# A change to a kernel

A Trainium2 kernel in raw Bass. Each change is traced through the code before it is run; then its result is given, and at the end why.

## The inputs

From the reference program:

~~~python
D_MODEL = 1024
BATCH = 1
SEQ = 512
DEPTH = 2
CHUNK = 64
MIX_WIDTH = D_MODEL
ATT_HEADS = 8
ATT_HEAD_DIM = 64
ATT_WIDTH = ATT_HEADS * ATT_HEAD_DIM
LEFT_CHUNKS = 8
BAND = (LEFT_CHUNKS + 1) * CHUNK
REL_CLIP = 256
RET_HEADS = 4
RET_HEAD_DIM = 128
RET_WIDTH = RET_HEADS * RET_HEAD_DIM
SPLIT_WIDTHS = (ATT_WIDTH, ATT_WIDTH, ATT_WIDTH, ATT_WIDTH,
                RET_WIDTH, RET_WIDTH, RET_WIDTH, RET_WIDTH)
IN_WIDTH = sum(SPLIT_WIDTHS)
EPS = 1e-6
ROPE_BASE = 10000.0
NEG_INF = -1e30
DEPTH_2 = 1
D_MIX = D_MODEL
N_MIXERS = 4
GROUP_W = D_MIX // N_MIXERS
HEAD_DIM = 64
N_HEADS_GROUP = GROUP_W // HEAD_DIM
QK_SCALE = HEAD_DIM ** -0.5
POOL_WINDOWS = (2, 4, 8, 16)
POOL_CH = GROUP_W // len(POOL_WINDOWS)
MAX_WINDOW = 16
RWKV_DECAY_LORA = 64
RWKV_A_LORA = 64
RWKV_GATE_LORA = 128
RWKV_COLS = 3 * GROUP_W + RWKV_DECAY_LORA + RWKV_A_LORA + RWKV_GATE_LORA
RWKV_GN_EPS = 64e-5
GLA_GATE_LORA = 16
GLA_GATE_TAU = 16.0
GLA_COLS = 4 * GROUP_W + GLA_GATE_LORA
def setup_inputs(seed=0):
    out = dict(first_inputs(seed))
    for name, value in second_inputs(seed + 1).items():
        if name != "x":
            out[name + "_2"] = value
    return out
def setup_inputs(seed=0):
    import zlib
    import numpy as np
    out = dict(_drawn_inputs(seed))
    spreads = {}
    factors = {'rel_bias': 6.771,
     'pool_b_2': 8.0,
     'rwkv_w2_2': 2.879,
     'rwkv_k_k_2': 15.825,
     'rwkv_ln_w_2': 2.683,
     'rwkv_ln_b_2': 29.314}
    for name, (base, spread) in spreads.items():
        noise = np.random.default_rng([zlib.crc32(name.encode()), seed]).standard_normal(out[name].shape)
        drawn = base * np.exp(spread * noise) if base else spread * noise
        out[name] = __import__('jax').numpy.asarray(drawn.astype(out[name].dtype))
    for name, factor in factors.items():
        out[name] = (out[name] * factor).astype(out[name].dtype)
    return out
~~~

## The kernel

This version passes the check below. Parts that the changes do not touch are left out, as marked.

~~~python
import math
from contextlib import ExitStack
import concourse.bass as bass
import numpy as np
from concourse import mybir
F32 = mybir.dt.float32
F32R = mybir.dt.float32r
I32 = mybir.dt.int32
ALU = mybir.AluOpType
ACT = mybir.ActivationFunctionType
AX_X = mybir.AxisListType.X
P = 128
SEQ = 512
D = 1024
KT = D // P
TT = SEQ // P
CHUNK = 64
CLIP = 256
ATT_HEADS, ATT_DIM = 8, 64
RET_HEADS, RET_DIM = 4, 128
EPS = 1e-6
GN_EPS = 64e-5
NEG_INF = -1e30
D_FF = 2816
FT = D_FF // P
G = 256
UNIT = 1024
RAW = 4
SPLIT = 3
BANKS = 8
LEVELS = (64, 32, 16, 8, 4, 2, 1)
HALF_E = math.exp(-0.5)
ROUND = 12582912.0
COLS = {}
# ... lines 35 to 39 left out
N_COLS = sum(n for _, n in COLS.values())
SHARED = {"ident": (0, 128), "inv_freq": (128, 64)}
N_SHARED = 192
MIXER = {"same_head": (0, 128), "before": (128, 128), "upto": (256, 128), "pairs": (384, 7 * 128),
         "pairs_ts": (384 + 896, 128), "restart": (1408, 512), "inv_count": (1920, 1024)}
N_MIXER = 1920
class Queue:
    def __init__(self, sem, chained=False):
        self.sem, self.count, self.steps, self.waited = sem, 0, [], {}
        self.chained = chained
    def wait(self, *tokens):
        for token in tokens:
            if token is None:
                continue
            sem, value = token
            if value > self.waited.get(sem, 0):
                self.waited[sem] = value
                self.steps.append(lambda eng, s=sem, v=value: eng.wait_ge(s, v))
    def do(self, emit, *tokens):
        self.wait(*tokens)
        if self.chained:
            self.wait(self.now())
        self.count += 1
        self.steps.append(lambda eng: emit(eng).then_inc(self.sem, 1))
        return (self.sem, self.count)
    def quiet(self, emit, *tokens):
        self.wait(*tokens)
        self.steps.append(emit)
    def dma(self, emit, sem, value, *tokens):
        self.wait(*tokens)
        self.steps.append(lambda eng: emit(eng).then_inc(sem, 16))
        return (sem, value)
    def now(self):
        return (self.sem, self.count) if self.count else None
    def run(self, eng):
        for step in self.steps:
            step(eng)
def unit_order(t):
    order = []
# ... lines 79 to 82 left out
    def feed_forward(which):
        units = [t["w_ffn_in"][which, f] for f in range(2 * FT)]
        return units + [t["w_ffn_out"][which, f][:, a:min(a + UNIT, D_FF)]
                        for f in range(KT) for a in range(0, D_FF, UNIT)]
    def mixer_tiles(*tiles):
        return [t["w_mix_f"][f] for f in tiles]
    def mixer_group(g):
        return [t["w_mix_tok"][g, u] for u in range(4)]
# ... lines 91 to 99 left out
def build(nc, t):
    with ExitStack() as ctx:
        def sbuf(name, shape, dt=F32):
            return ctx.enter_context(nc.sbuf_tensor(f"sb_{name}", shape, dt))
        def sem(name):
            return ctx.enter_context(nc.semaphore(name))
        pe, dve, act, pool, sp = (Queue(sem(f"done_{n}"), n in ("dve", "act", "pool")) for n in ("pe", "dve", "act", "pool", "sp"))
        class Region:
            def __init__(self, at, end):
                self.at, self.end = -(-at // 32) * 32, end
            def room(self, name, *shape, dt=F32):
                names[name] = names.get(name, 0) + 1
                size = -(-int(np.prod(shape)) * 4 // 32) * 32
                assert self.at + size <= self.end, (name, self.at + size, self.end)
                h = nc.alloc_sbuf_tensor_at(f"sb_{name}_{names[name]}", [P, *shape], dt, offset=self.at)
                self.at += size
                return h[(slice(None),) * (1 + len(shape))]
        names = {}
        stay = Region(nc.sbuf_base, nc.sbuf_usable_end // 32 * 32)
# ... lines 119 to 123 left out
        shared = stay.room("shared", N_SHARED)
        ones = stay.room("ones", P)
        square = stay.room("square", 2, SEQ)
        square_sum = stay.room("square_sum", SEQ)
        inv_rms = stay.room("inv_rms", SEQ)
        inv_rms_t = stay.room("inv_rms_t", TT)
        small = stay.room("small", 256)
        positions = stay.room("positions", TT, dt=I32)
        rotary_at = stay.at
        cos2, sin2 = stay.room("cos2", TT, P), stay.room("sin2", TT, P)
        xg_at = stay.at // 32 * 32
        xg = Region(xg_at, stay.end)
        xg_high, xg_low = xg.room("xg_high", KT, SEQ, dt=F32R), xg.room("xg_low", KT, SEQ, dt=F32R)
        phase_at = xg.at
        banks = [ctx.enter_context(nc.psum_tensor(f"bank{i}", [P, 512], F32)) for i in range(BANKS)]
        def col(name, i, rows=slice(0, P)):
            at = COLS[name][0] + i
            return cols[rows, at:at + 1]
        ident = shared[:, 0:128]
        bank_free = [[] for _ in range(BANKS)]
        turn = [0]
        held = set()
        def take():
            while True:
                i = turn[0] % BANKS
                turn[0] += 1
                if i not in held:
                    return i
        def psum_group(i, out, pairs, *tokens):
            pe.wait(*bank_free[i])
            pe.wait(*tokens)
            for n, (lhsT, rhs) in enumerate(pairs):
                first, last = n == 0, n == len(pairs) - 1
                emit = (lambda e, o=out, l=lhsT, r=rhs, f=first, z=last:
                        e.matmul(o, l, r, start=f, stop=z))
                if last:
                    return pe.do(emit)
                pe.quiet(emit)
        def transposes(i, blocks, *tokens):
            pe.wait(*bank_free[i])
            pe.wait(*tokens)
            for n, (out, in_) in enumerate(blocks):
                emit = lambda e, o=out, a=in_: e.transpose(o, a, ident)
                if n == len(blocks) - 1:
                    return pe.do(emit)
                pe.quiet(emit)
        raw_sem = [sem(f"weights_{i}") for i in range(RAW)]
        raw_free = [None] * RAW
        split_free = [None] * SPLIT
        order = unit_order(t)
        loaded, parts, used = [], [], [0]
        def load_unit():
            n = len(loaded)
            dram, slot = order[n], n % RAW
            dst = raw[:, slot, 0:dram.shape[-1]]
            loaded.append((dst, sp.dma(lambda e: e.dma_start(dst, dram), raw_sem[slot],
                                       16 * (n // RAW + 1), raw_free[slot])))
        def split_unit():
            n = len(parts)
            src, token = loaded[n]
            width, slot = src.shape[-1], n % SPLIT
            high, low = w_high[:, slot, 0:width], w_low[:, slot, 0:width]
            rounded = copy_act(high, src, token, split_free[slot])
            raw_free[n % RAW] = tt(dve, low, src, high.bitcast(F32), ALU.subtract, rounded)
            parts.append((high, low, raw_free[n % RAW]))
            if len(loaded) < len(order):
                load_unit()
        def next_unit():
            n = used[0]
            used[0] += 1
            while len(parts) < min(n + SPLIT, len(order)):
                split_unit()
            return n % SPLIT, parts[n]
        def three_passes(out, w, v, first, last):
            for n, (a, b) in enumerate(((w[0], v[0]), (w[0], v[1]), (w[1], v[0]))):
                yield (lambda e, a=a, b=b, f=(first and n == 0), z=(last and n == 2):
                       e.matmul(out, a, b, start=f, stop=z))
        def run_products(slot, emits):
            for emit in emits[:-1]:
                pe.quiet(emit)
            split_free[slot] = pe.do(emits[-1])
            return split_free[slot]
        def feature_major(n_units, k_tiles, rhs, *tokens):
            i, k = take(), 0
            pe.wait(*bank_free[i])
            pe.wait(*tokens)
            for _ in range(n_units):
                slot, (high, low, ready) = next_unit()
                pe.wait(ready)
                n_tiles = high.shape[-1] // P
                for j in range(n_tiles):
                    c = slice(j * P, (j + 1) * P)
                    *v, made = rhs(k)
                    pe.wait(made)
                    passes = list(three_passes(banks[i][:, :], (high[:, c], low[:, c]), v, k == 0,
                                               k == k_tiles - 1))
# ... lines 220 to 225 left out
        def token_major(pieces):
            out = [take() for _ in range(TT)]
            held.update(out)
            for i in out:
                pe.wait(*bank_free[i])
            pe.wait(xg_made[-1])
            for u in range(KT // 2):
                slot, (high, low, ready) = next_unit()
                pe.wait(ready)
                emits = []
                for j in range(2):
                    k, c = 2 * u + j, slice(j * 512, (j + 1) * 512)
                    for tile, i in enumerate(out):
                        r = slice(tile * P, (tile + 1) * P)
                        emits += three_passes(banks[i][:, :], (xg_high[:, k, r], xg_low[:, k, r]),
                                              (high[:, c], low[:, c]), k == 0, k == KT - 1)
                n = len(emits) // pieces
                for piece in range(pieces - 1):
                    for emit in emits[piece * n:(piece + 1) * n]:
# ... lines 245 to 253 left out
        def xg_tile(k):
            return xg_high[:, k, :], xg_low[:, k, :], xg_made[k]
        def fence():
            ends = [q.now() for q in (pe, dve, act, pool)]
            for q in (dve, act, pool):
                q.wait(*ends)
        def phase():
            fence()
            return Region(phase_at, stay.end)
        def copy_act(out, in_, *tokens, func=ACT.Identity, scale=1.0, bias=0.0, accum=None):
            return act.do(lambda e: e.activation(out, in_, func, bias=bias, scale=scale,
                                                 accum_out=accum), *tokens)
        def tt(q, out, a, b, op, *tokens):
            return q.do(lambda e: e.tensor_tensor(out, a, b, op), *tokens)
        def ts(q, out, a, s1, s2, op0, op1, *tokens):
            return q.do(lambda e: e.tensor_scalar(out, a, s1, s2, op0, op1), *tokens)
        def stt(out, a, s, b, op0, op1, *tokens):
            return dve.do(lambda e: e.scalar_tensor_tensor(out=out, in0=a, scalar=s, in1=b, op0=op0,
                                                           op1=op1), *tokens)
        def recip(out, in_, *tokens):
            return dve.do(lambda e: e.reciprocal(out, in_), *tokens)
        def split_from_bank(high, low, i, *tokens):
            src = banks[i][:, :]
            if len(high.shape) == 3:
                src = src.rearrange("p (f c) -> p f c", c=P)
            rounded = copy_act(high, src, *tokens)
            bank_free[i] = [tt(dve, low, src, high.bitcast(F32), ALU.subtract, rounded)]
            return bank_free[i][0]
        cols_sem, fixed_sem = sem("cols_load"), sem("fixed_loads")
        cols_in = sp.dma(lambda e: e.dma_start(cols, t["cols"]), cols_sem, 16)
        load_unit()
        x_loaded = []
        for f in range(KT):
            x_sem = sem(f"x_load_{f}")
            x_loaded.append(act.dma(lambda e, f=f: e.dma_start(x[:, f, :], t["xT"][:, f, :]), x_sem, 16))
        for out, src in ((shared, t["shared"]), (positions, t["positions"])):
            pool.dma(lambda e, o=out, s=src: e.dma_start(o, s), fixed_sem, 0)
        fixed_in = (fixed_sem, 32)
        load_unit()
        sp.wait(x_loaded[KT // 2])
        for _ in range(RAW - 2):
            load_unit()
        ones_set = dve.do(lambda e: e.memset(ones[:, :], 1.0))
        for q in (dve, act):
            q.wait(cols_in)
        pe.wait(ones_set)
        square_free = [None, None]
        summed = [None, None]
        def square_in(f, *tokens):
            if f == 0:
                summed[0] = copy_act(square_sum, x[:, f, :], *tokens, summed[1], func=ACT.Square)
            else:
                squared = copy_act(square[:, f % 2, :], x[:, f, :], *tokens, square_free[f % 2],
                                   func=ACT.Square)
                square_free[f % 2] = summed[0] = tt(pool, square_sum, square_sum, square[:, f % 2, :],
                                                    ALU.add, squared, summed[0])
        def finish_norm():
            b = take()
            for tile in range(TT):
                summed[1] = psum_group(b, banks[b][:, tile:tile + 1],
                                       [(square_sum[:, tile * P:(tile + 1) * P], ones[:, 0:1])], summed[0])
            root = copy_act(inv_rms_t, banks[b][:, 0:TT], summed[1], dve.now(), func=ACT.Sqrt,
                            scale=1.0 / D, bias=EPS)
            bank_free[b] = [root]
            side = recip(inv_rms_t, inv_rms_t, root)
            diagonal = square[:, 0, :].rearrange("p (a b) -> p a b", b=P)
            spread = tt(dve, diagonal, ident.unsqueeze(1).to_broadcast([P, TT, P]),
                        inv_rms_t.unsqueeze(2).to_broadcast([P, TT, P]), ALU.mult, *square_free)
            i = take()
            square_free[0] = psum_group(i, banks[i][:, :], [(ones, square[:, 0, :])], spread)
            done = copy_act(inv_rms, banks[i][:, :], square_free[0])
            bank_free[i] = [done]
            return done, side
        def gained(f, gain, *tokens):
            high = copy_act(xg_high[:, f, :], x[:, f, :], *tokens, scale=col(gain, f))
            xg_made[f] = stt(xg_low[:, f, :], x[:, f, :], col(gain, f), xg_high[:, f, :].bitcast(F32),
                             ALU.mult, ALU.subtract, high)
        def norm_of_stream(gain, ready):
            for f in range(KT):
                gained(f, gain, ready(f), pe_used_xg[0])
            for f in range(KT):
                square_in(f)
        def apply_norm(gain, write, rms_done):
            for f in range(KT):
                write(f, stt(x[:, f, :], x[:, f, :], col(gain, f), inv_rms, ALU.mult, ALU.mult,
                             rms_done))
        def output_product(n_units, rhs, k_tiles, factor, next_gain, *tokens):
            for f in range(KT):
                i, done = feature_major(n_units, k_tiles, rhs, *tokens)
                added = stt(x[:, f, :], banks[i][:, :], factor, x[:, f, :], ALU.mult, ALU.add, done)
                bank_free[i] = [added]
                if next_gain:
                    gained(f, next_gain, added, pe_used_xg[0])
                square_in(f, added)
        pe_used_xg = [None]
        strip_sem, decay_sem = [sem(f"strips_{i}") for i in range(2)], sem("decays")
        split_unit()
        norm_of_stream("gain0", lambda f: x_loaded[f])
        pos_f = small[:, 0:TT]
        TWO_PI = 2 * math.pi
        part1 = 6.28125
        part2 = round((TWO_PI - part1) * 2 ** 21) / 2 ** 21
        part3 = TWO_PI - part1 - part2
        for q in (pe, dve, act, pool):
            q.wait(fixed_in)
        ready = dve.do(lambda e: e.tensor_copy(pos_f, positions[:, :]))
        first = Region(phase_at, stay.end)
        angle, turns = first.room("angle", TT, 64), first.room("turns", TT, 64)
        for tile in range(TT):
            made = ts(dve, angle[:, tile, :], shared[:, 128:192], pos_f[:, tile:tile + 1], None,
                      ALU.mult, ALU.bypass, ready)
        made = ts(dve, turns, angle, 1.0 / TWO_PI, ROUND, ALU.mult, ALU.add, made)
        made = ts(dve, turns, turns, ROUND, None, ALU.subtract, ALU.bypass, made)
        for part in (part1, part2, part3):
            made = stt(angle, turns, -part, angle, ALU.mult, ALU.add, made)
        made = ts(dve, angle, angle, math.pi * (1 - 1e-7), -math.pi * (1 - 1e-7), ALU.min, ALU.max, made)
        sin_plus = copy_act(sin2[:, :, 64:128], angle, made, func=ACT.Sin)
        sin_minus = copy_act(sin2[:, :, 0:64], angle, func=ACT.Sin, scale=-1.0)
        absolute = copy_act(turns, angle, made, func=ACT.Abs)
        cos_a = copy_act(cos2[:, :, 0:64], turns, absolute, func=ACT.Sin, scale=-1.0, bias=math.pi / 2)
        rotary = copy_act(cos2[:, :, 64:128], turns, absolute, func=ACT.Sin, scale=-1.0,
                          bias=math.pi / 2)
        def layer(n, next_gain):
            region = phase()
            tok = {name: region.room(name, TT, 512) for name in ("av", "ag", "rq", "rk", "rv", "rg")}
            att_at = region.at
            att2 = region.room("att", 2, 1280)
            prob = Region(att_at, region.at).room("prob", 4, SEQ)
            rot = region.room("rot", 3, SEQ)
            decays = region.room("decays", RET_HEADS, SEQ)
            y_at = region.at
            qT = region.room("qT", 4, SEQ)
            kT = region.room("kT", 4, SEQ)
            strips = region.room("strips", 4, SEQ)
            probT = region.room("probT", 2, SEQ)
            decays_in = pool.dma(lambda e: e.dma_start(decays, t["decays"]), decay_sem, 16 * (n + 1))
            def load_strips(half, *tokens):
                loaded = pool.dma(lambda e: e.dma_start(strips, t["strips"][n, half]),
                                  strip_sem[half], 16 * (n + 1), *tokens)
                return pool.do(lambda e: e.memset(strips[0:64, :, 448:512], NEG_INF), loaded)
            strips_in = [load_strips(0), None]
            rms_done = side = None
            qk_done = None
            for f in range(8):
                i, done = feature_major(1, KT, xg_tile)
                if f == 0:
                    rms_done, side = finish_norm()
                out = qT[:, f, :] if f < 4 else kT[:, f - 4, :]
                qk_done = stt(out, banks[i][:, :], ATT_DIM ** -0.5 if f < 4 else 1.0, inv_rms,
                              ALU.mult, ALU.mult, done, rms_done)
                bank_free[i] = [qk_done]
            landed = {}
            def group_steps(names, pieces):
                for name in names:
                    yield from token_major(pieces)
                    out, done = token_major_result
                    for tile, i in enumerate(out):
                        landed[name] = copy_act(tok[name][:, tile, :], banks[i][:, :], done, side,
                                                func=ACT.Silu if name in ("ag", "rg") else ACT.Identity,
                                                scale=inv_rms_t[:, tile:tile + 1])
                        bank_free[i] = [landed[name]]
                    pe_used_xg[0] = pe.now()
                    yield
            turned, rot_free = {}, [None]
            def rotate(name, tile):
                src = tok[name][:, tile, :].rearrange("p (h d) -> p h d", d=P)
                a, b, r = (rot[:, s, :].rearrange("p (h d) -> p h d", d=P) for s in range(3))
                c = cos2[:, tile, :].unsqueeze(1).to_broadcast([P, 4, P])
                s_lo = sin2[:, tile, 0:64].unsqueeze(1).to_broadcast([P, 4, 64])
                s_hi = sin2[:, tile, 64:128].unsqueeze(1).to_broadcast([P, 4, 64])
                tt(dve, a, src, c, ALU.mult, landed[name], rotary)
                tt(dve, b[:, :, 0:64], src[:, :, 64:128], s_lo, ALU.mult)
                tt(dve, b[:, :, 64:128], src[:, :, 0:64], s_hi, ALU.mult)
                return tt(dve, r, a, b, ALU.add, rot_free[0])
            def turn_rotated(name, tile, rotated):
                i = take()
                rot_free[0] = transposes(
                    i, [(banks[i][:, h * P:(h + 1) * P], rot[:, 2, h * P:(h + 1) * P])
                        for h in range(4)], rotated)
                turned[name] = copy_act(tok[name][:, tile, :], banks[i][:, :], rot_free[0])
                bank_free[i] = [turned[name]]
            for _ in group_steps(("rq",), 1):
                pass
            for name, before in (("rk", "rq"), ("av", "rk")):
                steps = group_steps((name,), 1)
                for tile in range(TT):
                    rotated = rotate(before, tile)
                    next(steps)
                    turn_rotated(before, tile, rotated)
                for _ in steps:
                    pass
            for _ in group_steps(("ag",), 1):
                pass
            filler = group_steps(("rv", "rg"), 4)
            steps = [(h, q) for h in range(ATT_HEADS) for q in range(TT)]
            state = {}
            def scores(h, q):
                r = slice(64 * (h % 2), 64 * (h % 2) + 64)
                i = take()
                keys = (q + 1) * P
                done = psum_group(i, banks[i][:, 0:keys],
                                  [(qT[r, h // 2, q * P:(q + 1) * P], kT[r, h // 2, 0:keys])], qk_done)
                if (h, q) == (4, 0):
# ... lines 457 to 461 left out
                before = state.get(prev(h, q, 4))
                s["biased"] = dve.do(lambda e: e.tensor_tensor_reduce(
                    out=s["p"], in0=banks[i][:, 0:keys], in1=strips[:, h % 4, 512 - keys:512],
                    scale=1.0, scalar=-3e38, op0=ALU.add, op1=ALU.max,
                    accum_out=small[:, stat:stat + 1]), done, strips_in[h // 4],
                    before and before["turned"])
                bank_free[i] = [s["biased"]]
                minus = ts(dve, small[:, stat + 1:stat + 2], small[:, stat:stat + 1], -1.0, None,
                           ALU.mult, ALU.bypass, s["biased"])
                s["exp"] = copy_act(s["p"], s["p"], minus, func=ACT.Exp,
                                    bias=small[:, stat + 1:stat + 2], accum=small[:, stat + 2:stat + 3])
            def prev(h, q, n):
                k = h * TT + q - n
                return (k // TT, k % TT)
            def turn_probs(h, q):
# ... lines 477 to 483 left out
                s["probT"] = copy_act(s["buf"][:, 0:(q + 1) * P], banks[i][:, 0:(q + 1) * P],
                                      s["turned"], before and before["used"])
                bank_free[i] = [s["probT"]]
                s["inv"] = recip(small[:, s["stat"] + 3:s["stat"] + 4],
                                 small[:, s["stat"] + 2:s["stat"] + 3], s["exp"])
            def values(h, q):
                s = state[(h, q)]
                i = take()
                s["used"] = psum_group(i, banks[i][:, 0:ATT_DIM],
                                       [(s["buf"][:, k * P:(k + 1) * P],
                                         tok["av"][:, k, h * ATT_DIM:(h + 1) * ATT_DIM])
                                        for k in range(q + 1)], s["probT"], landed["av"])
                gate = tok["ag"][:, q, h * ATT_DIM:(h + 1) * ATT_DIM]
                s["out"] = stt(gate, banks[i][:, 0:ATT_DIM], small[:, s["stat"] + 3:s["stat"] + 4], gate,
                               ALU.mult, ALU.mult, s["used"], s["inv"], landed["ag"])
                bank_free[i] = [s["out"]]
            for n_step in range(len(steps) + 3):
                if n_step < len(steps):
                    scores(*steps[n_step])
                next(filler, None)
                if n_step >= 3:
                    values(*steps[n_step - 3])
                if 2 <= n_step < len(steps) + 2:
                    turn_probs(*steps[n_step - 2])
            for _ in filler:
# ... lines 509 to 513 left out
            def ret_scores(h):
                att = att2[:, h % 2, :]
                for j in range(TT):
                    width = (TT - j) * P
                    i = take()
                    kh = tok["rk"][:, j, h * P:(h + 1) * P]
                    qh = tok["rq"][:, j:TT, h * P:(h + 1) * P]
                    done = psum_group(i, banks[i][:, 0:width].rearrange("p (a b) -> p a b", b=P),
                                      [(kh, qh)], turned["rk"], turned["rq"])
                    weighted[h] = tt(dve, att[:, offs[j]:offs[j] + width], banks[i][:, 0:width],
                                     decays[:, h, 0:width], ALU.mult, done, decays_in, att_free[h % 2])
                    bank_free[i] = [weighted[h]]
            def ret_values(h):
# ... lines 527 to 529 left out
                for q in range(TT):
                    done = psum_group(i, banks[i][:, q * P:(q + 1) * P],
                                      [(att[:, offs[j] + (q - j) * P:offs[j] + (q - j + 1) * P],
                                        tok["rv"][:, j, h * P:(h + 1) * P]) for j in range(q + 1)],
                                      weighted[h], landed["rv"])
                att_free[h % 2] = done
                stat = 32 + 12 * h
                ss, root, inv = (small[:, stat + 4 * k:stat + 4 * k + 4] for k in range(3))
                for q in range(TT):
                    summed = copy_act(rot[:, 0, q * P:(q + 1) * P], banks[i][:, q * P:(q + 1) * P],
                                      done, rot_free[0], func=ACT.Square, accum=ss[:, q:q + 1])
                rooted = copy_act(root, ss, summed, func=ACT.Sqrt, scale=1.0 / RET_DIM, bias=EPS)
                inverted = recip(inv, root, rooted)
                for q in range(TT):
                    gate = tok["rg"][:, q, h * P:(h + 1) * P]
                    out = stt(gate, banks[i][:, q * P:(q + 1) * P], inv[:, q:q + 1], gate, ALU.mult,
                              ALU.mult, inverted, landed["rg"])
                bank_free[i] = [out]
                held.discard(i)
                return out
            over = Region(y_at, stay.end)
            y_high, y_low = (over.room(part, KT, SEQ, dt=F32R) for part in ("y_high", "y_low"))
            def turn_output(half, name, tile, made):
                i = take()
                done = transposes(i, [(banks[i][:, f * P:(f + 1) * P],
                                       tok[name][:, tile, f * P:(f + 1) * P]) for f in range(4)], made)
                part = (slice(None), slice(4 * half, 4 * half + 4), slice(tile * P, (tile + 1) * P))
                return split_from_bank(y_high[part], y_low[part], i, done)
            for h in range(RET_HEADS + 1):
                if h < RET_HEADS:
                    ret_scores(h)
                    turn_output(0, "ag", h, att_out)
                if h:
                    ret_out = ret_values(h - 1)
            for tile in range(TT):
                y_done = turn_output(1, "rg", tile, ret_out)
            output_product(1, lambda k: (y_high[:, k, :], y_low[:, k, :], y_done), KT, 1.0, next_gain)
        layer(0, "gain1")
        layer(1, None)
        rms_done, _ = finish_norm()
        made = {}
        apply_norm("final_gain", lambda f, token: made.__setitem__(f, token), rms_done)
        norm_of_stream("norm_ffn1", lambda f: made[f])
        def feed_forward(which, next_gain):
            region = phase()
            h_high, h_low = (region.room(part, FT, SEQ, dt=F32R) for part in ("h_high", "h_low"))
            gate = region.room("gate", 2, SEQ)
            up = region.room("up", 2, SEQ)
            h_made = []
            rms_done = None
            for f in range(FT):
                b = f % 2
                ig, gate_done = feature_major(1, KT, xg_tile)
                if f == 0:
                    rms_done, _ = finish_norm()
                iu, up_done = feature_major(1, KT, xg_tile)
                gated = tt(dve, gate[:, b, :], banks[ig][:, :], inv_rms, ALU.mult, gate_done, rms_done)
                bank_free[ig] = [gated]
                silu = copy_act(gate[:, b, :], gate[:, b, :], gated, func=ACT.Silu)
                upped = tt(dve, up[:, b, :], banks[iu][:, :], inv_rms, ALU.mult, up_done)
                bank_free[iu] = [upped]
                product = tt(dve, up[:, b, :], gate[:, b, :], up[:, b, :], ALU.mult, silu, upped)
                rounded = copy_act(h_high[:, f, :], up[:, b, :], product)
                h_made.append(tt(dve, h_low[:, f, :], up[:, b, :], h_high[:, f, :].bitcast(F32),
                                 ALU.subtract, rounded))
            pe_used_xg[0] = pe.now()
            output_product(3, lambda k: (h_high[:, k, :], h_low[:, k, :], h_made[k]), FT, 0.5, next_gain)
        def over_tiles(ap, n=TT):
            return ap.unsqueeze(1).to_broadcast([P, n, ap.shape[-1]])
        def mixers():
# ... lines 600 to 609 left out
            loads = [(mixer, t["mixer"]), (rows, t["rows"]), (lora, t["lora"]),
                     (gla_w2[0:16, :], t["gla_w2"]), (pool_w, t["pool_w"])]
            for out, src in loads:
                pool.dma(lambda e, o=out, s=src: e.dma_start(o, s), mixer_sem, 0)
            mixer_in = (mixer_sem, 16 * len(loads))
            def table(name):
                at, n = MIXER[name]
                return mixer[:, at:at + n]
# ... lines 618 to 630 left out
            def projected():
                i, done = feature_major(1, KT, xg_tile)
                if not norms:
                    norms.extend(finish_norm())
                return i, done
            region = Region(near_at, stay.end)
            pad = 16
            p_in, s2, s4 = (region.room(n, 2, SEQ + pad) for n in ("p_in", "s2", "s4"))
# ... lines 639 to 657 left out
            def pool_outputs():
                for f in range(2):
                    for r in (slice(0, 64), slice(64, 128)):
                        i = take()
                        done = psum_group(i, banks[i][r, :], [(pool_w[r, f, :], window[r, f, :])], pooled)
                        bank_free[i] = [ts(dve, y_pool[r, f, :], banks[i][r, :], col("pool_b", f, r),
                                           col("pool_scale", f, r), ALU.add, ALU.mult, done)]
            def to_token(y, f, y_tile, *tokens):
                i = take()
                done = transposes(i, [(banks[i][:, tile * P:(tile + 1) * P],
                                       y[:, tile, f * P:(f + 1) * P]) for tile in range(TT)], *tokens)
                return split_from_bank(y_high[:, y_tile, :], y_low[:, y_tile, :], i, done)
            def head_tile(h):
                return slice(64 * (h % 2), 64 * (h % 2) + 64), h // 2
            tiles4 = lambda ap: ap.rearrange("p (a b) -> p a b", b=P)
            flat = lambda ap: ap.rearrange("p a b -> p (a b)")
            def halves(ap, m, right, dims="p (n c) -> p n c"):
                v = ap.rearrange(dims, c=2 * m) if "t" not in dims else ap.rearrange(dims, t=TT, c=2 * m)
                at = slice(m, 2 * m) if right else slice(0, m)
                return v[:, :, at] if len(v.shape) == 3 else v[:, :, :, at]
            def pairs(m):
                n = LEVELS.index(m)
                return table("pairs")[:, n * P:(n + 1) * P]
            def pair_mask(m):
                v = halves(pairs(m), m, True)
                return v.unsqueeze(1).to_broadcast([P, TT, v.shape[1], m])
# ... lines 684 to 794 left out
            def value_steps(name, func):
                yield from token_major(1)
                out, done = token_major_result
                v2 = operands[name][3]
                for tile, i in enumerate(out):
                    s = inv_rms_t[:, tile:tile + 1]
                    copy_act(v2[:, tile, 0:G], banks[i][:, 0:G], done, norms[1], scale=s)
                    v_done[name] = copy_act(v2[:, tile, G:], banks[i][:, G:], func=func, scale=s)
                    bank_free[i] = [v_done[name]]
                yield
# ... lines 805 to 829 left out
            for q in (pe, dve, act, pool):
                q.wait(mixer_in)
            pool_outputs()
            copy_act(flat(low), flat(low), got, func=ACT.Ln)
# ... lines 834 to 863 left out
            def fill_hgrn(n):
                next(values_h if n < 4 else others if n < 9 else values_g)
# ... lines 866 to 873 left out
            def rwkv_steps():
                for f in range(8):
                    i, done = projected()
                    s = shifted[:, f % 2, :]
                    scaled = tt(dve, s, banks[i][:, :], inv_rms, ALU.mult, done, act.now())
                    bank_free[i] = [scaled]
                    own = copy_act(mixed[:, f, :], s, scaled, kept, scale=keep[:, f:f + 1])
                    mix[0] = stt(mixed[:, f, 1:], s[:, 0:SEQ - 1], col("rwkv_mu", f), mixed[:, f, 1:],
                                 ALU.mult, ALU.add, own)
                    yield
# ... lines 884 to 1001 left out
            XT, AT, X = (region.room(n, 4, TT * P) for n in ("XT", "AT", "X"))
# ... lines 1003 to 1006 left out
            def gram(h, left, right, *tokens):
                r, f = slice(64 * (h % 2), 64 * (h % 2) + 64), h // 2
                i = take()
                for tile in range(TT):
                    c = slice(tile * P, (tile + 1) * P)
                    done = psum_group(i, banks[i][:, c], [(left[r, f, c], right[r, f, c])], scaled)
                return i, done
            def masked(out, h, left, right, mask, *tokens):
                i, done = gram(h, left, right)
                made = tt(dve, tiles4(out), tiles4(banks[i][:, :]), over_tiles(mask), ALU.mult, done,
                          *tokens)
                bank_free[i] = [made]
                return made
            def per_tile(left, right, *tokens, out=lambda b, tile: b[:, tile * P:(tile + 1) * P]):
                i = take()
                for tile in range(TT):
                    done = psum_group(i, out(banks[i], tile), [(left(tile), right(tile))], *tokens)
                return i, done
            def tile_of(ap):
                return lambda tile: ap[:, tile * P:(tile + 1) * P]
            cols64 = lambda b, tile: b[:, tile * 64:(tile + 1) * 64]
            HEADS = range(4)
            x_done, xt_done, ct_free = {}, {}, [None, None]
            below = {}
            def next_below(m, h):
                below[h] = tt(pool, tiles4(CT[:, h % 2, :]), tiles4(AT[:, h, :]), over_tiles(pairs(m)),
                              ALU.mult, xt_done[h], ct_free[h % 2])
# ... lines 1034 to 1064 left out
                def update(ap, right, i, done, m=m):
                    part = halves(ap, m, right)
                    bank_free[i] = [tt(dve, part, part, banks[i][:, 0:256].rearrange(
                        "p (n c) -> p n c", c=m), ALU.subtract, done)]
                    return bank_free[i][0]
                def product(h):
                    i, done = per_tile(tile_of(CT[:, h % 2, :]), tile_of(X[:, h, :]), below[h], x_done[h])
                    ct_free[h % 2] = done
                    p_done[h] = copy_act(Pm[:, h, :], banks[i][:, :], done)
                    bank_free[i] = [p_done[h]]
                    if h < 2:
                        next_below(m, h + 2)
                    elif m < 32:
                        next_below(2 * m, h - 2)
                def updates(h):
                    if m < 32:
                        i, done = per_tile(tile_of(XT[:, h, :]), half_of(Pm[:, h, :], False), p_done[h],
                                           xt_done[h], out=compact)
                        x_done[h] = update(X[:, h, :], False, i, done)
                    i, done = per_tile(tile_of(Pm[:, h, :]), half_of(XT[:, h, :], True), p_done[h],
                                       xt_done[h], out=compact)
                    xt_done[h] = update(XT[:, h, :], True, i, done)
# ... lines 1087 to 1129 left out
            def output_parts():
                for f in range(KT):
                    i = take()
                    held.add(i)
                    pe.wait(*bank_free[i], y_done)
                    slot, (high, low, ready) = next_unit()
                    pe.wait(ready)
                    emits = []
                    for k in range(6):
# ... lines 1139 to 1149 left out
            U = kkE.rearrange("p a b -> p (a b)").rearrange("p (a b) -> p a b", b=G)
# ... lines 1151 to 1184 left out
            for c in range(n_chunks):
# ... lines 1186 to 1198 left out
                if c % 2 == 0:
                    o_bank = take()
                    held.add(o_bank)
                    pe.wait(*bank_free[o_bank])
                for f in range(2):
                    emit = (lambda e, o=banks[o_bank][r, f * P:(f + 1) * P],
# ... lines 1205 to 1208 left out
                    else:
                        s_read = pe.do(emit)
                next(filler, None)
                if c < n_chunks - 1:
# ... lines 1213 to 1223 left out
                if c % 2 == 1:
                    pe.wait(u_done, *m_done)
                    for h in HEADS:
                        v_cols, o_cols = slice(G + h * 64, G + (h + 1) * 64), slice(h * 64, (h + 1) * 64)
                        m_cols = slice(tile * P, (tile + 1) * P)
                        pe.quiet(lambda e, o=banks[o_bank][:, o_cols], l=M_rk[:, h, m_cols],
                                 v=tokB[:, tile, v_cols]:
                                 e.matmul(o, l, v, start=False, stop=False, skip_group_check=True))
                        done = pe.do(lambda e, o=banks[o_bank][:, o_cols], l=M_rb[:, h, m_cols],
                                     v=U[:, tile, o_cols]:
                                     e.matmul(o, l, v, start=False, stop=True, skip_group_check=True))
# ... lines 1235 to 1248 left out
            for f in range(KT):
                if f % 4 == 0:
                    slot, (high, low, ready) = next_unit()
                    pe.wait(ready)
                i = take()
                pe.wait(*bank_free[i], *y_rwkv)
                emits = []
                for k in range(2):
                    at = (2 * (f % 4) + k) * P
                    emits += three_passes(banks[i][:, :], (high[:, at:at + P], low[:, at:at + P]),
                                          (y_high[:, 6 + k, :], y_low[:, 6 + k, :]), k == 0, k == 1)
                done = run_products(slot, emits)
                added = tt(dve, x[:, f, :], x[:, f, :], banks[i][:, :], ALU.add, done)
                bank_free[i] = [added]
                gained(f, "norm_ffn2", added, pe_used_xg[0])
                square_in(f, added)
        feed_forward(0, "norm_mix")
        mixers()
        feed_forward(1, None)
        rms_done, _ = finish_norm()
        out_sem = sem("out_stored")
        sent = [0]
        def send(f, token):
            sent[0] += 1
            q = (sp, act)[f % 2]
            q.dma(lambda e: e.dma_start(t["outT"][:, f, :], x[:, f, :]), out_sem, 0, token)
        apply_norm("norm_final", send, rms_done)
        sp.wait((out_sem, 16 * sent[0]))
        block = ctx.enter_context(nc.Block())
        block.tensor(pe.run)
        block.vector(dve.run)
        block.scalar(act.run)
        block.gpsimd(pool.run)
        block.sync(sp.run)
def constants():
    f32 = np.float32
    shared = np.zeros((P, N_SHARED), f32)
    shared[:, 0:128] = np.eye(P)
    lin = np.linspace(0.0, 1.0, RET_DIM // 2, dtype=f32)
    shared[:, 128:192] = (f32(1.0) / np.power(f32(10000.0), lin)).astype(f32)
    j, i = np.arange(P)[:, None], np.arange(SEQ)[None, :]
    decays = np.zeros((P, RET_HEADS, SEQ), f32)
    for h in range(RET_HEADS):
        log_g = np.log1p(-(2.0 ** (-5.0 - h)))
        decays[:, h] = np.where(i // CHUNK >= j // CHUNK, RET_DIM ** -0.5 * np.exp(np.abs(i - j) * log_g), 0)
    r, c = np.arange(P)[:, None], np.arange(P)[None, :]
    mixer = np.zeros((P, N_MIXER + 1024), f32)
    def put(name, a):
        at, n = MIXER[name]
        mixer[:, at:at + n] = a.reshape(a.shape[0], n)
# ... lines 1299 to 1304 left out
    tokens = np.arange(SEQ)
# ... lines 1306 to 1308 left out
    put("inv_count", (1.0 / count).astype(f32))
    return shared, decays, mixer
def layouts(inputs):
    a = {k: np.asarray(v) for k, v in inputs.items()}
    def tiles(w, m=P):
        k, n = w.shape
        return w.reshape(k // P, P, n // m, m).transpose(2, 1, 0, 3).reshape(n // m, P, -1)
    def groups(w):
        k, n = w.shape
        return w.reshape(k // 256, 2, P, n // 512, 512).transpose(3, 0, 2, 1, 4).reshape(
            n // 512, k // 256, P, 1024)
    out = {"xT": a["x"][0].T.reshape(KT, P, SEQ).transpose(1, 0, 2),
           "positions": a["positions"].astype(np.int32).reshape(TT, P).T}
    w_in = a["w_in"]
    out["w_qk"] = np.stack([tiles(w[:, 0:1024]) for w in w_in])
    order = (4, 5, 2, 3, 6, 7)
    out["w_tok"] = np.stack([np.concatenate([groups(w[:, 512 * g:512 * g + 512]) for g in order])
                             for w in w_in])
    out["w_out"] = np.stack([tiles(w) for w in a["w_out"]])
# ... lines 1328 to 1334 left out
    out["w_ffn_out"] = np.stack([tiles(w) for _, w in ffn])
    named = {"gain0": a["norm_gain"][0], "gain1": a["norm_gain"][1], "final_gain": a["final_gain"],
             "norm_ffn1": a["norm_ffn1_2"], "norm_mix": a["norm_mix_2"], "norm_ffn2": a["norm_ffn2_2"],
             "norm_final": a["norm_final_2"], "pool_b": a["pool_b_2"], "pool_scale": a["pool_scale_2"],
             "rwkv_mu": a["rwkv_mu_2"], "rwkv_w0": a["rwkv_w0_2"], "rwkv_a0": a["rwkv_a0_2"],
             "rwkv_k_k": a["rwkv_k_k_2"], "rwkv_k_a": a["rwkv_k_a_2"], "rwkv_r_k": a["rwkv_r_k_2"],
# ... lines 1341 to 1360 left out
def kernel(**inputs):
    import concourse.bacc as bacc
    from concourse.bass_utils import run_bass_kernel_spmd
    nc = bacc.Bacc("TRN2", target_bir_lowering=False, num_devices=1)
    arrays = layouts(inputs)
    t = {k: nc.dram_tensor(k, v.shape, mybir.dt.from_np(v.dtype), kind="ExternalInput").ap()
         for k, v in arrays.items()}
    t["outT"] = nc.dram_tensor("outT", (P, KT, SEQ), F32, kind="ExternalOutput").ap()
    build(nc, t)
    got = run_bass_kernel_spmd(nc, [arrays], core_ids=[0]).results[0]["outT"]
    return got.transpose(2, 1, 0).reshape(1, SEQ, D)
~~~

## The check

Each version is built for the chip and then run in the instruction-level simulator with its race detector on. The run must end, and the outputs must be finite and agree with the reference within bounds. A version can fail by a data race, a semaphore race, a deadlock, NaN or inf, wrong values, a read of memory that it has not written, or a refusal by the build. The simulator fills memory that was never written with NaN and refuses most reads of bytes that still belong to an earlier tile. The race detector takes semaphore waits and drains, with what follows from them, as order. Queue order serves between TensorE's matmuls and transposes, except in the row-tile case below; on another engine it does not order a compute instruction's write after an earlier compute instruction's read, whatever the distance. It also counts as data races, when nothing orders them, two engines on one PSUM bank and 32-partition quadrant, reads included; two matmuls from different row tiles of one tiling mode into one bank and quadrant; and two Pool instructions in which different Q7 cores both read or both write the same 16 partitions, the cores being counted from each operand's start partition. A wait on an engine's compute instruction covers its earlier compute instructions. Most reads of SBUF or PSUM bytes last written under another tensor's name are refused, padding included.

## Change 1, to the kernel above

~~~diff
--- before.py
+++ after.py
@@ -188,12 +188,13 @@
             parts.append((high, low, raw_free[n % RAW]))
             if len(loaded) < len(order):
                 load_unit()
+        def split_ahead():
+            while len(parts) < min(used[0] + SPLIT, len(order)):
+                split_unit()
         def next_unit():
-            n = used[0]
+            split_ahead()
             used[0] += 1
-            while len(parts) < min(n + SPLIT, len(order)):
-                split_unit()
-            return n % SPLIT, parts[n]
+            return (used[0] - 1) % SPLIT, parts[used[0] - 1]
         def three_passes(out, w, v, first, last):
             for n, (a, b) in enumerate(((w[0], v[0]), (w[0], v[1]), (w[1], v[0]))):
                 yield (lambda e, a=a, b=b, f=(first and n == 0), z=(last and n == 2):
@@ -299,13 +300,13 @@
         pe.wait(ones_set)
         square_free = [None, None]
         summed = [None, None]
-        def square_in(f, *tokens):
+        def square_in(f, *tokens, adder=pool):
             if f == 0:
                 summed[0] = copy_act(square_sum, x[:, f, :], *tokens, summed[1], func=ACT.Square)
             else:
                 squared = copy_act(square[:, f % 2, :], x[:, f, :], *tokens, square_free[f % 2],
                                    func=ACT.Square)
-                square_free[f % 2] = summed[0] = tt(pool, square_sum, square_sum, square[:, f % 2, :],
+                square_free[f % 2] = summed[0] = tt(adder, square_sum, square_sum, square[:, f % 2, :],
                                                     ALU.add, squared, summed[0])
         def finish_norm():
             b = take()
@@ -331,11 +332,14 @@
         def norm_of_stream(gain, ready):
             for f in range(KT):
                 gained(f, gain, ready(f), pe_used_xg[0])
+            sum_squares()
+        def sum_squares():
+            split_ahead()
             for f in range(KT):
-                square_in(f)
-        def apply_norm(gain, write, rms_done):
+                square_in(f, adder=dve)
+        def normalise(gain, follow, rms_done):
             for f in range(KT):
-                write(f, stt(x[:, f, :], x[:, f, :], col(gain, f), inv_rms, ALU.mult, ALU.mult,
+                follow(f, stt(x[:, f, :], x[:, f, :], col(gain, f), inv_rms, ALU.mult, ALU.mult,
                              rms_done))
         def output_product(n_units, rhs, k_tiles, factor, next_gain, *tokens):
             for f in range(KT):
@@ -349,30 +353,32 @@
         strip_sem, decay_sem = [sem(f"strips_{i}") for i in range(2)], sem("decays")
         split_unit()
         norm_of_stream("gain0", lambda f: x_loaded[f])
-        pos_f = small[:, 0:TT]
-        TWO_PI = 2 * math.pi
-        part1 = 6.28125
-        part2 = round((TWO_PI - part1) * 2 ** 21) / 2 ** 21
-        part3 = TWO_PI - part1 - part2
-        for q in (pe, dve, act, pool):
-            q.wait(fixed_in)
-        ready = dve.do(lambda e: e.tensor_copy(pos_f, positions[:, :]))
-        first = Region(phase_at, stay.end)
-        angle, turns = first.room("angle", TT, 64), first.room("turns", TT, 64)
-        for tile in range(TT):
-            made = ts(dve, angle[:, tile, :], shared[:, 128:192], pos_f[:, tile:tile + 1], None,
-                      ALU.mult, ALU.bypass, ready)
-        made = ts(dve, turns, angle, 1.0 / TWO_PI, ROUND, ALU.mult, ALU.add, made)
-        made = ts(dve, turns, turns, ROUND, None, ALU.subtract, ALU.bypass, made)
-        for part in (part1, part2, part3):
-            made = stt(angle, turns, -part, angle, ALU.mult, ALU.add, made)
-        made = ts(dve, angle, angle, math.pi * (1 - 1e-7), -math.pi * (1 - 1e-7), ALU.min, ALU.max, made)
-        sin_plus = copy_act(sin2[:, :, 64:128], angle, made, func=ACT.Sin)
-        sin_minus = copy_act(sin2[:, :, 0:64], angle, func=ACT.Sin, scale=-1.0)
-        absolute = copy_act(turns, angle, made, func=ACT.Abs)
-        cos_a = copy_act(cos2[:, :, 0:64], turns, absolute, func=ACT.Sin, scale=-1.0, bias=math.pi / 2)
-        rotary = copy_act(cos2[:, :, 64:128], turns, absolute, func=ACT.Sin, scale=-1.0,
-                          bias=math.pi / 2)
+        def rotary_tables(region):
+            pos_f = small[:, 0:TT]
+            TWO_PI = 2 * math.pi
+            part1 = 6.28125
+            part2 = round((TWO_PI - part1) * 2 ** 21) / 2 ** 21
+            part3 = TWO_PI - part1 - part2
+            for q in (pe, dve, act, pool):
+                q.wait(fixed_in)
+            ready = dve.do(lambda e: e.tensor_copy(pos_f, positions[:, :]))
+            angle, turns = region.room("angle", TT, 64), region.room("turns", TT, 64)
+            for tile in range(TT):
+                made = ts(dve, angle[:, tile, :], shared[:, 128:192], pos_f[:, tile:tile + 1], None,
+                          ALU.mult, ALU.bypass, ready)
+            made = ts(dve, turns, angle, 1.0 / TWO_PI, ROUND, ALU.mult, ALU.add, made)
+            made = ts(dve, turns, turns, ROUND, None, ALU.subtract, ALU.bypass, made)
+            for part in (part1, part2, part3):
+                made = stt(angle, turns, -part, angle, ALU.mult, ALU.add, made)
+            made = ts(dve, angle, angle, math.pi * (1 - 1e-7), -math.pi * (1 - 1e-7), ALU.min, ALU.max, made)
+            sin_plus = copy_act(sin2[:, :, 64:128], angle, made, func=ACT.Sin)
+            sin_minus = copy_act(sin2[:, :, 0:64], angle, func=ACT.Sin, scale=-1.0)
+            absolute = copy_act(turns, angle, made, func=ACT.Abs)
+            cos_a = copy_act(cos2[:, :, 0:64], turns, absolute, func=ACT.Sin, scale=-1.0, bias=math.pi / 2)
+            rotary = copy_act(cos2[:, :, 64:128], turns, absolute, func=ACT.Sin, scale=-1.0,
+                              bias=math.pi / 2)
+            return rotary
+        rotary = []
         def layer(n, next_gain):
             region = phase()
             tok = {name: region.room(name, TT, 512) for name in ("av", "ag", "rq", "rk", "rv", "rg")}
@@ -421,7 +427,7 @@
                 c = cos2[:, tile, :].unsqueeze(1).to_broadcast([P, 4, P])
                 s_lo = sin2[:, tile, 0:64].unsqueeze(1).to_broadcast([P, 4, 64])
                 s_hi = sin2[:, tile, 64:128].unsqueeze(1).to_broadcast([P, 4, 64])
-                tt(dve, a, src, c, ALU.mult, landed[name], rotary)
+                tt(dve, a, src, c, ALU.mult, landed[name], rotary[0])
                 tt(dve, b[:, :, 0:64], src[:, :, 64:128], s_lo, ALU.mult)
                 tt(dve, b[:, :, 64:128], src[:, :, 0:64], s_hi, ALU.mult)
                 return tt(dve, r, a, b, ALU.add, rot_free[0])
@@ -432,6 +438,8 @@
                         for h in range(4)], rotated)
                 turned[name] = copy_act(tok[name][:, tile, :], banks[i][:, :], rot_free[0])
                 bank_free[i] = [turned[name]]
+            if n == 0:
+                rotary.append(rotary_tables(Region(att_at, stay.end)))
             for _ in group_steps(("rq",), 1):
                 pass
             for name, before in (("rk", "rq"), ("av", "rk")):
@@ -567,9 +575,8 @@
         layer(0, "gain1")
         layer(1, None)
         rms_done, _ = finish_norm()
-        made = {}
-        apply_norm("final_gain", lambda f, token: made.__setitem__(f, token), rms_done)
-        norm_of_stream("norm_ffn1", lambda f: made[f])
+        normalise("final_gain", lambda f, token: gained(f, "norm_ffn1", token, pe_used_xg[0]), rms_done)
+        sum_squares()
         def feed_forward(which, next_gain):
             region = phase()
             h_high, h_low = (region.room(part, FT, SEQ, dt=F32R) for part in ("h_high", "h_low"))
@@ -1272,7 +1279,7 @@
             sent[0] += 1
             q = (sp, act)[f % 2]
             q.dma(lambda e: e.dma_start(t["outT"][:, f, :], x[:, f, :]), out_sem, 0, token)
-        apply_norm("norm_final", send, rms_done)
+        normalise("norm_final", send, rms_done)
         sp.wait((out_sem, 16 * sent[0]))
         block = ctx.enter_context(nc.Block())
         block.tensor(pe.run)
~~~

### Trace

1. The diff, hunk by hunk.
- `split_ahead` is factored out of `next_unit`. It touches `parts`, `used`, `loaded`, the raw slots (4) and the split slots (3).
- `square_in` gains `adder=pool`, which picks the engine adding into `square_sum`.
- `norm_of_stream` ends in the new `sum_squares`, which calls `split_ahead` and then adds on `dve`. `apply_norm` becomes `normalise`.
- The rotary code becomes `rotary_tables(region)`, including `for q in (pe, dve, act, pool): q.wait(fixed_in)`. It touches `small[:, 0:4]`, `angle`, `turns`, `cos2`, `sin2`, `shared` and `positions`.
- `rotate` reads `rotary[0]`.
- Layer 0 calls `rotary_tables(Region(att_at, stay.end))` after the q/k loop.
- After layer 1, `normalise` calls `gained` per tile, then `sum_squares`. The last `normalise` calls `send`.

2. `next_unit` and `split_ahead`. The old bound was `n + SPLIT` with n = `used[0]` before the increment. The new one evaluates `used[0] + SPLIT` before the increment, so it is the same number. The return value `(used[0] - 1) % SPLIT` is again n % 3. For used = 0, parts fill to 3. For used = 5, parts fill to 8, and part 7 takes slot 1, last held by part 4. The results agree.

3. `split_ahead` called early from `sum_squares`. At the start, `split_unit()` has made part 0, so parts 1 and 2 are made with `split_free` None. Each split sets `raw_free[n % RAW]` before `load_unit` reuses that slot: after part 0, unit 4 goes to raw slot 0 with the token of the subtraction. After layer 1, can a split overwrite a slot whose product is not yet queued? Part `used+2` takes the slot of part `used-1`, whose `split_free[slot] = pe.do(emits[-1])` was set when layer 1's last output product was queued. The slot's wait exists, so this closes.

4. Sum of squares on `dve`. For f = 0, ACT writes `square_sum` after `summed[1]`, the last reader on TensorE. For f = 1, ACT writes `square[:, 1, :]` and DVE adds after `squared` and `summed[0]`. For f = 7, `square_free[1]` is the DVE token of f = 5, and ACT waits for it. The DVE queue is chained, so each add waits for the previous one. VectorE's `tensor_tensor` on two SBUF inputs at partition 0 is legal. In `finish_norm`, TensorE waits on `summed[0]`, now a DVE token. Closed by `squared, summed[0]`.

5. With the early adds off Pool, is `pool.now()` at layer 0's fence a problem? Pool has issued only DMAs, so `now()` returns None and `wait` skips None. The fence still makes Pool wait for DVE and ACT. Nothing breaks there.

6. `normalise` with `gained`. For each f, DVE writes `x[:, f, :]`, ACT reads it with that token and writes `xg_high`, and DVE waits for `high` and writes `xg_low`. ACT's writes also wait on `pe_used_xg[0]`, set after the last token-major group of layer 1. Later ACT squares read x after the DVE tokens that ACT already waited for. This is ordered.

7. Space and names for `angle` and `turns`. Each is 4 × 64 × 4 = 1024 bytes per partition, so they cover `att_at` to `att_at + 2048`. `att2` is 2 × 1280 × 4 = 10240 bytes there, and `prob` is 8192 bytes over the same start. The rows `rot`, `decays`, `qT`, `kT` and `strips` lie beyond. Is anything written there before the tables? In layer 0 nothing has touched `prob` or `att2` yet. The first later writer is the DVE add in `scores`. ACT's last read of `turns` produces `rotary`, and DVE waits for it in `rotate` through `tt(dve, a, src, c, ALU.mult, landed[name], rotary[0])`, queued before any `scores`. The overlap is ordered, and the later tensors write before they read.

8. `small[:, 0:4]` is written and read on the chained DVE queue, and the statistics of `scores` follow in the same queue. `rotary.append` runs at n = 0 before the first `rotate`, and layer 1 reuses item 0. Both close.

9. The moved wait. Its writers are `for out, src in ((shared, t["shared"]), (positions, t["positions"])): pool.dma(... fixed_sem, 0)`, two DMAs adding 16 each, with `fixed_in = (fixed_sem, 32)`. Which instructions read `shared` or `positions`, and does each follow a wait for 32?
The transposes read `ident` on TensorE, first in `turn_rotated`, after the tables, so they are covered. The table code itself waits first.
`finish_norm` also reads it: `spread = tt(dve, diagonal, ident.unsqueeze(1).to_broadcast([P, TT, P]), ...)`, with `ident = shared[:, 0:128]`.

10. Position of the first `finish_norm`. In `layer(0, ...)` the loop `for f in range(8)` calls `finish_norm()` at `if f == 0`. `rotary_tables` is called only after that loop, just before `group_steps(("rq",), 1)`. The DVE queue therefore holds, in order, the squares' adds, the fence waits, the `recip`, `spread`, eight q/k scalings (with splits among them), and only then `wait_ge(fixed_sem, 32)`. Before the change, that wait stood before `layer(0, ...)`, ahead of `spread`.

11. Can another wait carry the order to `spread`? Its tokens are `square_free` plus the chain. The DVE queue has waited on `cols_in` (`cols_sem`), on ACT tokens, and on the fence. ACT's waits cover `x_loaded[f]`, each with its own semaphore, and `cols_in`. SP waits only on x loads and raw slots.
Pool issues the `shared` DMA and never waits for it before the table code. Its strips load has a separate semaphore, and DVE waits for that only in `scores`. The Trainium skill's DMA page says that DMAs through the same queue are not ordered in completion and that only the full completion count shows landed data. No other DMA's completion that the DVE queue has waited for before `spread` serves here.
The partly omitted `feature_major` hides a few lines, but the printed wait on `fixed_in` is in `rotary_tables`, and nothing printed puts one earlier.

12. Form of the failure. The DMA write of `shared` and the DVE read of its columns 0 to 127 have no ordering. The load is issued near the start, while `spread` comes after the eight x tiles and the first projection, so the bytes will very likely have landed by then. A NaN or an unwritten read is thus less likely than the race report, which does not depend on timing.

13. Remaining places. The final `normalise` with `send` keeps its old order, and the wait for `out_sem` is unchanged. No operand is newly illegal.

14. Forecast: the race between the `shared` load and `spread` in the first `finish_norm` is met first, on every schedule. The other moved accesses close. A data race is expected.

Verdict before the run: it fails with a data race (chance of passing: 4 in 100).

### Result

The version failed with a data race.

~~~text
RaceCondition: Single-core race (core 0)
READ(sb_shared_1_54) without proper synchronization with prior op WRITE(sb_shared_1_54) that updates fixed_loads to 16, but this READ only waited on fixed_loads >= 0. The prior op is SDMA packets on SWDGE queue 0 (qPoolDynamic) engines 0,1,2,3,4,5,6,7,8,9,10,11,12,13,14,15 (#0 on engine 0).
Prior Instruction I-14864 :  PL DMACopy out=[dt.float32@sb_shared_1_54_set:[[192, 128], [1, 192]]] in=[dt.float32@shared_set:[[192, 128], [1, 192]]] queue=qPoolDynamic mode=Copy oob_is_err=True cce_op=AluOpType.bypass single_packet=False ant_dge_precooked=False  update:S[fixed_loads]+=16
Current Instruction I-8484 : DVE TensorTensor wait:S[done_dve]>=20 out=[dt.float32@sb_square_1_56_set:[[1024, 128], [1, 512]]] in=[dt.float32@sb_shared_1_54_set:[[192, 128], [0, 4], [1, 128]], dt.float32@sb_inv_rms_t_1_59_set:[[4, 128], [1, 4], [0, 128]]] op=AluOpType.mult  update:S[done_dve]++1
~~~

## Trying a fix

Steps 9 to 11 found this fault. `I-8484` is `spread`, reading `ident` from `sb_shared_1_54` after `done_dve` 20, with `fixed_loads` still at 0. `I-14864` is the `shared` load, first of two increments, so `spread` itself needs `fixed_in` at 32.

~~~diff
--- before.py
+++ after.py
@@ -320,5 +320,6 @@
             diagonal = square[:, 0, :].rearrange("p (a b) -> p a b", b=P)
             spread = tt(dve, diagonal, ident.unsqueeze(1).to_broadcast([P, TT, P]),
-                        inv_rms_t.unsqueeze(2).to_broadcast([P, TT, P]), ALU.mult, *square_free)
+                        inv_rms_t.unsqueeze(2).to_broadcast([P, TT, P]), ALU.mult, fixed_in,
+                        *square_free)
             i = take()
             square_free[0] = psum_group(i, banks[i][:, :], [(ones, square[:, 0, :])], spread)
~~~

DVE now waits for `fixed_sem` at 32 before its first read of `ident`. Both Pool loads are issued at the start without a wait, so no cycle arises, and `Queue.wait` drops the repeats. TensorE still waits in `rotary_tables` before `turn_rotated`. No count or space total moves. The remaining risk is a fault hidden behind this one, in the moved tables or the sums on DVE; their printed accesses are ordered. Chance of passing: 93 in 100.

The patched version passed the check.

The run confirms that `spread` lacked only the load's completion; the patched version was not run on a chip. The patch cures the fault with no more order than the read needs, and gives up no part of the change. No other printed place needs mending. One wording is false: "with `fixed_loads` still at 0". The message's `>= 0` describes what the read had waited for, not the semaphore's value.

## Why change 1 failed

The deciding rule is the Trainium skill's, on its DMA page: only the full completion count shows that data has landed. Before the change, the four waits stood ahead of `layer(0, ...)` and covered every read of `ident`. On a chip nothing orders the load before the read either; it would probably have landed by then, but that is not run.

The trace in hindsight. The forecast was right, and steps 9 to 11 decided it.

Step 8 is inexact in "the statistics of `scores` follow in the same queue": the sum at `stat + 2` is written by ACT through `accum=`, and it is ordered because that activation waits for DVE's `minus`.

Step 11 leaned on `feature_major`, partly left out; the message settles that no hidden wait covered the read. The patched version shows that the early splits, the DVE adds, the `gained` order and the `att_at` overlap raise nothing in the simulator.

To carry over. When a semaphore wait moves together with a block of code into a function called later, list every reader of the loaded tensor on each queue, aliases such as `ident` included, and check that each is still ordered after the load, by a wait ahead of it on its own queue or by a token from an engine that has already waited.
